# A change to a kernel

A Trainium2 kernel in raw Bass. Each change is traced through the code before it is run; then its result is given, and at the end why.

## The inputs

From the reference program:

~~~python
D_MODEL = 1024
BATCH = 1
SEQ = 256
DEPTH = 4
CTX_LEN = 256
GRID_W = 64
N_MIXERS = 3
WIDTH = D_MODEL
POOL_WINDOWS = (2, 4, 8, 16)
N_POOL_GROUPS = 4
POOL_GROUP = WIDTH // N_POOL_GROUPS
HEAD_DIM = 64
N_HEADS = WIDTH // HEAD_DIM
WIN_ROWS_MAX = 8
WIN_COLS = 16
CONV_WIDTH = 3
EPS = 1e-6
N_POOL_LAYERS = (DEPTH + 2) // 3
N_NA_LAYERS = (DEPTH + 1) // 3
N_CONV_LAYERS = DEPTH // 3
DEPTH_2 = 2
CHUNK = 64
D_HEAD = 64
QBLOCK = 128
ROPE_THETA = 10000.0
A_HEADS = 4
A_DV = 2 * D_HEAD
B_HEADS = 8
B_LOOKBACK = 8
B_BAND = (B_LOOKBACK + 1) * CHUNK
B_MAX_REL = 256
B_REL_SIZE = CHUNK + B_MAX_REL
C_HEADS = 4
C_DV = 2 * D_HEAD
N_BRANCH = 3
D_FF = 2816
A_QK = A_HEADS * 2 * D_HEAD
A_V = A_HEADS * A_DV
B_QKV = B_HEADS * D_HEAD
C_QK = C_HEADS * D_HEAD
C_V = C_HEADS * C_DV
SPLITS = (A_QK, A_QK, A_V, B_QKV, B_QKV, B_QKV, C_QK, C_QK, C_V, C_V, N_BRANCH * D_MODEL)
IN_COLS = sum(SPLITS)
_drawn_inputs = setup_inputs
def setup_inputs(seed=0):
    out = dict(first_inputs(seed))
    for name, value in second_inputs(seed + 1).items():
        if name != "x":
            out[name + "_2"] = value
    return out
def setup_inputs(seed=0):
    import zlib
    import numpy as np
    out = dict(_drawn_inputs(seed))
    spreads = {}
    factors = {'norm_g': 2.746,
     'na_rpb': 8.0,
     'conv_db': 8.0,
     'ffn1_norm_2': 3.905,
     'a_q_norm_2': 7.157,
     'a_k_norm_2': 6.998,
     'a_lambda_k1_2': 3.426,
     'a_subln_2': 13.165,
     'b_q_norm_2': 8.0,
     'b_k_norm_2': 8.0,
     'c_out_norm_2': 6.845,
     'ffn2_norm_2': 3.981,
     'b_rel_bias_2': 3.465}
    for name, (base, spread) in spreads.items():
        noise = np.random.default_rng([zlib.crc32(name.encode()), seed]).standard_normal(out[name].shape)
        drawn = base * np.exp(spread * noise) if base else spread * noise
        out[name] = __import__('jax').numpy.asarray(drawn.astype(out[name].dtype))
    for name, factor in factors.items():
        out[name] = (out[name] * factor).astype(out[name].dtype)
    return out
~~~

## The kernel

This version passes the check below. Parts that the changes do not touch are left out, as marked.

~~~python
from contextlib import ExitStack
import concourse.bass as bass
from concourse import mybir
F32 = mybir.dt.float32
F32R = mybir.dt.float32r
ALU = mybir.AluOpType
ACT = mybir.ActivationFunctionType
AX = mybir.AxisListType
P = 128
D = 1024
SEQ = 256
NT = SEQ // P
KC = D // P
EPS = 1e-6
DEPTH = 4
HD = 64
# ... lines 17 to 32 left out
ADA_ORDER = (0, 2, 1, 3) + tuple(range(4, DEPTH * ADA_COLS))
ADA_AT = {"p0_in": {5: 4, 7: 5, 9: 6, 11: 7, 13: 8, 15: 9},
          "na_in": {5: 10, 7: 11, 9: 12, 11: 13, 13: 14, 15: 15, 17: 16, 19: 17},
          "cv_in": {5: 18, 9: 19, 13: 20, 26: 21}, "p3_in": {5: 22, 11: 23}}
def ada_sent(stage, g):
    places = ADA_AT.get(stage, {})
# ... lines 39 to 42 left out
AQ, AK, AV, BQ, BK, BV, CQ, CK, CV, CG, GATES = 0, 512, 1024, 1536, 2048, 2560, 3072, 3328, 3584, 4096, 4608
# ... lines 44 to 53 left out
NA_UNITS = 16
# ... lines 55 to 69 left out
PLAN = [("p0_in", 16, 4), ("p0_grp", 2, 2), ("p0_out", 8, 2), ("na_in", 32, 8), ("na_out", 8, 2),
# ... lines 71 to 82 left out
def ada_of(stage, n):
    return {g - 4 * n: a for g, a in ADA_AT.get(stage, {}).items() if g // 4 == n}
class Signal:
    def __init__(self, sem, name, marks):
        self.sem, self.name, self.n, self.marks = sem, name, 0, marks
    def one(self, what):
        self.n += 1
        self.marks[self.name, what] = self.n
        return 1
    def count(self, what):
        return self.marks.get((self.name, what), 1)
def on(base, step, i):
    return base if i is None else i * step + base
def free(ap, dims, at=0):
# ... lines 97 to 102 stand in the diff
            return ctx.enter_context(nc.sbuf_tensor(name, shape, dt))
        def sem(name):
            return ctx.enter_context(nc.semaphore(name))
# ... lines 106 to 108 left out
        xt_hi = [sb("xt_hi", [P, KC, SEQ], F32R)]
        xt_lo = [sb("xt_lo", [P, KC, SEQ], F32R)]
# ... lines 111 to 115 left out
        pt = sb("pt", [P, 2048])
        ident = sb("ident", [P, P])
# ... lines 118 to 120 left out
        mods = sb("mods", [P, DEPTH * 24, 2])
        gains = sb("gains", [P, DEPTH, 2, KC])
        cond = sb("cond", [P, KC, 32])
# ... lines 124 to 133 left out
        xt_hi.append(nc.alloc_sbuf_tensor_at("xt_hi_ctx", [P, KC, SEQ], F32R, offset=where))
        xt_lo.append(nc.alloc_sbuf_tensor_at("xt_lo_ctx", [P, KC, SEQ], F32R, offset=where + KC * SEQ * 4))
        qk_hi = nc.alloc_sbuf_tensor_at("qk_hi", [P, 24, SEQ], F32R, offset=where)
        proj_r = nc.alloc_sbuf_tensor_at("proj_r", [P, NT * IN_COLS], F32R, offset=nc.lookup_mloc(proj).addr)
        ps = ctx.enter_context(nc.psum_tensor("ps", [P, 8, 512], F32))
        raw_in = [sem(f"raw_in{s}") for s in range(SLOTS)]
        ada_in = [[sem(f"ada_in{u}{k}") for k in range(4)] for u in range(2)]
        ada_used, ada_copied, ada_turned, ada_summed, ada_read = (
            sem(x) for x in ("ada_used", "ada_copied", "ada_turned", "ada_summed", "ada_read"))
        hi_done = sem("hi_done")
        lo_done = sem("lo_done")
        group_used = sem("group_used")
        acc_free = [sem("acc_free0"), sem("acc_free1")]
        param_in, x_in, ctx_in, const_in = sem("param_in"), sem("x_in"), sem("ctx_in"), sem("const_in")
        bias_in = [sem("bias_in0"), sem("bias_in1")]
        scratch_in, rel_in = sem("scratch_in"), sem("rel_in")
        bias_masked = sem("bias_masked")
# ... lines 151 to 156 stand in the diff
        def reads(b, i=None):
            return on(b // 2 + 2, 1, i)
# ... lines 159 to 162 left out
        def ada_slot(k, a):
            if ada_place(a):
                return proj[:, 8192 + k * 1024:8192 + (k + 1) * 1024]
            return (pt[:, 0:1024], pt[:, 1024:2048], bias[:, 2048:3072], free(proj[:, 0:1], [[1, 1024]], 14336))[k]
# ... lines 167 to 176 left out
        def na_out_bank(u):
            return 2 if u < NA_UNITS - 3 else 4
# ... lines 179 to 183 left out
        def turn_bank(key, t, u):
            if key == "p0":
# ... lines 186 to 191 left out
        def stage_before(stage):
            return PLAN[[p[0] for p in PLAN].index(stage) - 1][0]
        def hidden_buffer(j):
            return (1, 0, 1)[j // 4]
# ... lines 196 to 203 stand in the diff
            else:
                engine.wait_ge(pe_done, pe_s.count(("sum", stage, t, nb)))
# ... lines 206 to 220 left out
        def pj(col, n, width, t=None, at=0, p0=0, p1=P):
            base = proj[p0:p1, 0:1]
            if t is None:
                return free(base, [[width, NT], [1, n]], at + col)
            return free(base, [[1, n]], at + t * width + col)
        block = ctx.enter_context(nc.Block())
        @block.sync
        def _(sp):
# ... lines 229 to 237 left out
            def ada_weights(a):
                v = I["ada_w"][ADA_ORDER[a] // ADA_COLS].rearrange("(c p) n -> p c n", p=P)
                for k in range(4):
                    before = a - 2 if a <= ADA_FIRST else a - 1
                    if before >= 0:
                        sp.wait_ge(ada_used, 4 * before + k + 1)
# ... lines 244 to 246 left out
            def load_bias(hp):
                for h, t, rq in ((h, t, rq) for h in range(2) for t in range(NT) for rq in range(2)):
                    src = bass.AP(na_rows.tensor, (2 * hp + h) * RPB_HEAD + (7 - 2 * t - rq) * RPB_C + 15,
# ... lines 250 to 252 left out
            def narrow(w, blocks, nw, stage=None, prev=None, order=None):
                v = w.rearrange("(c p) n -> p c n", p=P)
                def groups(n0, n, i=None):
                    for j in range(n * 4):
                        b = on(n0 + j // 4, 2, i)
                        c = (j % 4) * 2
                        send(v[:, c:c + 2, bass.ds(b * nw, nw)], [[nw, 2], [1, nw]], i)
# ... lines 260 to 284 left out
            def wide(w, chunks):
                k = chunks // 8
                if k > 1:
                    with sp.Fori(0, k) as i:
                        for j in range(8):
                            send(w[bass.ds(i * 1024 + j * P, P), :], [[1, D]], i)
# ... lines 291 to 298 left out
            def tables_of(l, part):
                if part == 0:
                    for k, name in enumerate(("a_q_norm_2", "a_k_norm_2")):
                        send_table(head_gain[:, k, :], bass.AP(I[name].tensor, l * HD, [[0, P], [1, HD]]))
                    for k, name in enumerate(("b_q_norm_2", "b_k_norm_2")):
                        for p in (0, HD):
                            send_table(mix_cols[p:p + HD, k:k + 1], bass.AP(I[name].tensor, l * HD, [[1, HD], [1, 1]]))
# ... lines 306 to 395 left out
        def _(act):
            parts = [0]
            def split(n, i=None):
                for _ in range(n):
# ... lines 400 to 404 left out
                    act.activation(w_hi[:, g % SLOTS, :], raw[:, g % SLOTS, :],
                                   ACT.Copy).then_inc(hi_done, 1)
# ... lines 407 to 409 left out
            load(ident[:], I["ident"], param_in)
            for name, r, n in (("c", 0, 8), ("c_ctx", 8, 8), ("ffn1_norm_2", C_FFN1, 16), ("mix_norm_2", C_MIX, 16),
                               ("ffn2_norm_2", C_FFN2, 16), ("pool_scale", C_PSCALE, 16), ("conv_dw", C_DW, 24),
                               ("conv_db", C_DB, 8)):
                load(proj[r:r + n, 0:P], bass.AP(I[name].tensor, 0, [[P, n], [1, P]]), param_in)
            load(proj[0:96, P:2 * P], bass.AP(I["ada_b"].tensor, 0, [[P, 96], [1, P]]), param_in)
            load(proj[96:128, P:2 * P], bass.AP(I["norm_g"].tensor, 0, [[P, 32], [1, P]]), param_in)
            load(x_res[:], I["x"].rearrange("a (t p) d -> p (a t) d", p=P), x_in)
            act.wait_ge(dve_done, dve_s.count("cols"))
            act.activation(free(cond[:, 0:1, 0:1], [[1, 2], [32, KC]]), free(cols[:, 0:1], [[8, 2], [1, 8]], C_COND), ACT.Silu).then_inc(act_done, act_s.one("cond"))
# ... lines 420 to 438 left out
            def rows_normed(key, t):
                act.wait_ge(dve_done, dve_s.count(("rinv", key, t)))
                act.activation(pj(t * D, D, D, t=0), stream(t), ACT.Copy, scale=rstat[:, t:t + 1]).then_inc(act_done, act_s.one(("xn", key, t)))
# ... lines 442 to 444 left out
            def gained(key, t, u, l):
                n = KC // units_of(t)
                act.wait_ge(pe_done, pe_s.count(("tp", key, t, u)))
                for f in range(u * n, (u + 1) * n):
                    v = ps[:, turn_bank(key, t, u), (f % n) * P:(f % n + 1) * P]
                    last = act.activation(v, v, ACT.Identity, scale=gains[:, l, t // 2, f:f + 1],
                                          bias=mods[:, 24 * l + f, t // 2:t // 2 + 1])
                last.then_inc(act_done, act_s.one(("full", key, t, u)))
            def high_of_tile(key, t, prev=None, half=None, some=None, by_act=()):
                n = KC // units_of(t)
                for u in some or (range(units_of(t)) if half is None else units_of_half(t, half)):
# ... lines 456 to 460 left out
                    act.activation(xt_hi[t // 2][:, u * n:(u + 1) * n, (t % 2) * P:(t % 2 + 1) * P],
                                   ps[:, turn_bank(key, t, u), 0:n * P].rearrange("p (c n) -> p c n", c=n),
                                   ACT.Copy).then_inc(act_done, act_s.one(("xhi", key, t, u)))
            def high_of_normed(key, t, prev, gain, unit=None):
                for u in range(4) if unit is None else (unit,):
                    act.wait_ge(pe_done, pe_s.count(("tp", key, t, u)))
                    tile_free(prev, t)
                    for f in (2 * u, 2 * u + 1):
                        last = act.activation(xt_hi[0][:, f, t * P:(t + 1) * P], ps[:, turn_bank(key, t, u), (f % 2) * P:(f % 2 + 1) * P],
                                              ACT.Copy, scale=cols[:, gain + f:gain + f + 1])
                    last.then_inc(act_done, act_s.one(("xhi", key, t, u)))
            def after_gated(key, prev, tiles, k):
# ... lines 473 to 478 left out
                l = {"na": 1, "cv": 2, "p3": 3}[key]
# ... lines 480 to 502 left out
            def high_of_psum(key, s, n, slot0=0, last=None, first=0):
                for k in range(n):
                    act.wait_ge(pe_done, pe_s.count(("tp", key, s, k)))
                    if last is not None:
# ... lines 507 to 517 stand in the diff
                    if streams == 1 and n == 0:
                        split(1)
                        load(free(bias[:, 0:1], [[1, 2048]]), I["bands"], table_in)
                        load(free(qt[:, 0:1, 0:1], [[1, D]]), bass.AP(I["final_g"].tensor, 0, [[0, P], [1, D]]), final_gain_in)
# ... lines 522 to 524 left out
                    if n == 2 and streams > 1:
                        load(na_rows[:, 0:NA_HEADS * RPB_HEAD], bass.AP(I["na_rpb"].tensor, 0, [[0, GRID_W], [1, NA_HEADS * RPB_HEAD]]),
                             scratch_in)
                    if n >= 2:
                        act.wait_ge(group_used, g + 4 * n + 3 + 1)
                        for s in range(streams):
                            bk = 4 * s + 2 * ((b + n) % 2)
# ... lines 532 to 537 stand in the diff
                def high_of_z(s, k):
                    act.wait_ge(pe_done, pe_s.count(("tp", name + "z", s, k)))
                    act.wait_ge(group_used, end_of(name + "_grp") + 1)
                    for c in range(2):
                        f = 2 * k + c
                        last = act.activation(xt_hi[s][:, f, :], ps[:, 4 + k, c * SEQ:(c + 1) * SEQ], ACT.Copy,
                                              scale=cols[:, C_PSCALE + 8 * j + f:C_PSCALE + 8 * j + f + 1])
# ... lines 545 to 558 stand in the diff
            def na_high(k):
                act.wait_ge(pe_done, pe_s.count(("tp", "naq", 0, k)))
                act.activation(qk_hi[:, 2 * k:2 * k + 2, :], ps[:, NA_TURN_BANK[k], :].rearrange("p (c n) -> p c n", c=2),
                               ACT.Copy, scale=0.125 if k < 4 else 1.0).then_inc(act_done, act_s.one(("qk_hi", "na", k)))
            def na_z_high(k):
                act.wait_ge(dve_done, dve_s.count(("na_z", k)))
                act.wait_ge(group_used, end_of("na_in") + 1)
                act.activation(xt_hi[0][:, 2 * k:2 * k + 2, :], ps[:, NA_Z_BANK[k], :].rearrange("p (c n) -> p c n", c=2),
                               ACT.Copy).then_inc(act_done, act_s.one(("xhi", "naz", 0, k)))
# ... lines 568 to 572 left out
            def na_layer():
                for n in range(4):
                    split(4)
                for n in range(4):
                    split(1)
# ... lines 578 to 583 stand in the diff
                        if i >= 3:
                            act.wait_ge(pe_done, pe_s.count(("na_t", i - 3, 1)))
                        act.activation(na_rows_of(i, [[512, 2], [1, 256]], 256), ps[:, 4:6, 256:512],
                                       ACT.Copy).then_inc(act_done, act_s.one(("na_c", i)))
                    if 1 <= i <= NA_UNITS:
# ... lines 589 to 597 left out
                    if i == NA_UNITS:
                        na_z_high(0)
                    if i >= 2:
                        u = i - 2
                        act.wait_ge(pe_done, pe_s.count(("na_t", u, 1)))
                        if u >= 2:
                            act.wait_ge(pe_done, pe_s.count(("na_out", u - 2)))
                        act.activation(pt[:, (u % 2) * 1024 + 512:(u % 2) * 1024 + 1024], ps[:, 7, :],
                                       ACT.Copy).then_inc(act_done, act_s.one(("na_pt", u, 1)))
                        if i == NA_UNITS:
# ... lines 608 to 615 left out
                for t in range(NT):
                    for h in range(4):
                        v = pj(4 * D - SEQ + h * HD, HD, NA_COLS, t=t)
                        r = NA_INV + 24 + 4 * t + h
                        last = act.activation(v, v, ACT.Copy, scale=rstat[:, r:r + 1])
                last.then_inc(act_done, act_s.one(("na_g", 3)))
# ... lines 622 to 628 stand in the diff
                    act.wait_ge(pe_done, pe_s.count(("tp", "cvz", 0, k)))
                    act.wait_ge(dve_done, dve_s.count("cv_pad"))
                    act.activation(free(proj[:, 0:1], [[ZT_ROW, 2], [1, SEQ]], ZT + 2 * k * ZT_ROW + 1),
                                   ps[:, CV_Z_BANK[k], :].rearrange("p (c n) -> p c n", c=2), ACT.Copy).then_inc(act_done, act_s.one(("zt", k)))
                def high_of_p(k):
                    act.wait_ge(dve_done, dve_s.count(("full", "cvp", 0, k)))
                    act.activation(xt_hi[1][:, 2 * k:2 * k + 2, :], ps[:, CV_P_BANK[k], :].rearrange("p (c n) -> p c n", c=2),
# ... lines 636 to 641 stand in the diff
                    if n == 7:
                        high_of_p(0)
                        high_of_p(1)
                        split(2)
                    if n in (5, 7):
# ... lines 647 to 653 stand in the diff
                split(1)
            def ffn(name, l):
                stage = f"{name}_in{l}"
                g, b = G0[stage], B0[stage]
                late = (name, l) == ("f1", 0)
                def pair(n, i=None, ahead=0):
                    split(4 - ahead, i)
                    act.wait_ge(group_used, on(g + 8 * n + 3 + 1, 8, i))
                    rows = pj(0, FF, FF)[:, :, bass.ds(on(n * 512, 512, i), 512)]
# ... lines 663 to 670 left out
                def high_of_hidden(j):
# ... lines 672 to 676 left out
                    act.activation(xt_hi[hidden_buffer(j)][:, 2 * (j % 4):2 * (j % 4) + 2, :], ps[:, 4 + j % 4, :].rearrange(
                        "p (c n) -> p c n", c=2), ACT.Copy).then_inc(act_done, act_s.one(("xhi", key, 0, j)))
# ... lines 679 to 700 left out
            def mix(l):
# ... lines 702 to 716 left out
                def turned(k):
                    act.wait_ge(pe_done, pe_s.count(("tp", f"q{l}", 0, k)))
                    chunk = MIX_TURNS[k][1]
                    act.activation(qt[:, chunk:chunk + 2, :], ps[:, 4 + k % 2, :].rearrange("p (c n) -> p c n", c=2),
                                   ACT.Copy, scale=0.125 if k >= 2 else 1.0).then_inc(act_done, act_s.one(("qt", l, k)))
# ... lines 722 to 732 left out
                def probabilities(i):
# ... lines 734 to 736 left out
                    act.activation(pt[:, (i % 2) * 768:(i % 2) * 768 + 384], ps[:, 6, 0:384],
                                   ACT.Copy).then_inc(act_done, act_s.one(("apt0", l, i)))
# ... lines 739 to 743 left out
                def y_high(br):
                    _, bank, hi, _ = MIX_Y[br]
                    for k in range(2):
                        act.wait_ge(pe_done, pe_s.count(("tp", f"y{br}{l}", 0, k)))
                        for c in range(2):
                            f = 2 * k + c
                            scale = mix_cols[:, 6:7] if br == 0 else mix_cols[:, 2 + f:3 + f]
                            last = act.activation(qk_hi[:, hi + f, :], ps[:, bank + k, c * SEQ:(c + 1) * SEQ], ACT.Copy, scale=scale)
                        last.then_inc(act_done, act_s.one(("xhi", f"y{br}{l}", 0, k)))
                def b_high(i):
                    act.wait_ge(pe_done, pe_s.count(("ao", l, i)))
                    act.activation(qk_hi[:, MIX_Y[1][2] + i - 4, :], ps[:, 7, 0:SEQ],
                                   ACT.Copy).then_inc(act_done, act_s.one(("xhi", f"y1{l}", 0, i - 4)))
# ... lines 757 to 802 left out
                for k in range(4):
                    act.wait_ge(pe_done, pe_s.count(("tp", f"m{l}", 0, k)))
                    act.wait_ge(group_used, end_of(stage) + 1)
                    act.activation(xt_hi[0][:, 2 * k:2 * k + 2, :], ps[:, MERGED_BANK[k], :].rearrange("p (c n) -> p c n", c=2),
                                   ACT.Copy).then_inc(act_done, act_s.one(("xhi", f"m{l}", 0, k)))
# ... lines 808 to 815 left out
                high_of_tile("p0", t, half=0)
# ... lines 817 to 820 left out
                high_of_tile("p0", t, half=0)
            split(2)
            for t in range(2 * NT):
                high_of_tile("p0", t, half=1)
# ... lines 825 to 886 left out
        def _(pe):
            held, turned = {}, set()
            def read_out(bank):
                if bank in held:
                    reader, what = held.pop(bank)
                    pe.wait_ge(reader.sem, reader.count(what))
# ... lines 893 to 903 left out
            def ada_products(a, bank):
                for k in range(4):
                    pe.wait_ge(ada_in[ada_place(a)][k], ada_loads(a))
                    for c in range(2):
                        m = 2 * k + c
                        p0 = (m % 4) * 32
                        last = pe.matmul(ps[p0:p0 + 32, bank, :], cond[:, m, :], ada_slot(k, a)[:, c * 512:(c + 1) * 512],
                                         start=m < 4, stop=m >= 4)
                    last.then_inc(ada_used, 1)
# ... lines 913 to 960 left out
            def one_block(b, g, nw, tiles, i=None, ada={}, after=None, ctx_key=None, between=None):
                pe.wait_ge(acc_free[(b - 2) % 2], reads(b - 2, i))
                for k in range(4):
                    if after is not None and k == (0 if len(tiles) > NT else 1):
                        pe.wait_ge(ada_read, after + 1)
                    s = weights(g + k, i)
                    bank = bank_of(b - 1, 3)
                    if k in ada:
                        if len(tiles) > NT:
                            pe.wait_ge(acc_free[(b - 1) % 2], reads(b - 1))
                        if min(ada) < k:
                            pe.wait_ge(ada_read, ada[k])
# ... lines 973 to 991 left out
            def turn_half(t, half):
                pe.wait_ge(dve_done, dve_s.count(("xn", "p0", t)))
                turn_units("p0", t, units_of_half(t, half))
            def start():
                def part(t, k):
                    s = weights(k) if t == 0 else k
                    if t < 2 or k % 2 == 0:
                        pe.wait_ge(dve_done, dve_s.count(("xt", "p0", t, k if t < 2 else k // 2)))
# ... lines 1000 to 1010 left out
                pe.wait_ge(ada_read, 2)
# ... lines 1012 to 1020 left out
                read_out(bank_of(0, 2))
# ... lines 1022 to 1024 left out
                read_out(bank_of(0, 3))
# ... lines 1026 to 1028 left out
                pe.wait_ge(ada_read, ADA_FIRST)
# ... lines 1030 to 1035 left out
                read_out(2)
                read_out(3)
            def blocks(stage, n, nw, key, tiles=(0, 1)):
                g, b = G0[stage], B0[stage]
                ada = [ada_of(stage, j) for j in range(n)]
                after = [max(ada[j].values(), default=None) for j in range(n)]
# ... lines 1042 to 1045 left out
                if len(tiles) > 2:
                    for bank in range(4, 8):
                        read_out(bank)
                one_block(b + 1, g + 4, nw, tiles, ada=ada[1])
                if n >= 6 and stage not in ADA_AT:
# ... lines 1051 to 1082 left out
            def turn(key, s, k, src, reader, first=0, bank=None):
                if bank is None:
                    bank = 4 + (k + first) % 4
                read_out(bank)
                for c in range(2):
                    for t in range(NT):
# ... lines 1089 to 1104 stand in the diff
                bi = B0[name + "_in"]
                if l:
                    pe.wait_ge(table_in, 16)
                    pe.wait_ge(ada_read, DEPTH * ADA_COLS)
                else:
                    pe.wait_ge(const_in, 64)
                    pe.wait_ge(ada_read, max(ADA_AT["p0_in"].values()) + 1)
                for s in range(streams):
                    for k in range(4):
                        bank = 4 + k
                        if streams > 1 and s == 0 and k in (0, 2):
                            pe.wait_ge(acc_free[(bi + 2 + k // 2) % 2], reads(bi + 2 + k // 2))
                        read_out(bank)
# ... lines 1118 to 1125 left out
                        held[bank] = (dve_s, ("xt", name + "d", s, k))
                g, b = G0[name + "_grp"], B0[name + "_grp"]
                for h in range(2):
                    s = weights(g + h)
                    pe.wait_ge(acc_free[(bi + 2 + h) % 2], reads(bi + 2 + h))
                    for t in tiles:
                        if t % 2 == 0:
                            pe.wait_ge(dve_done, dve_s.count(("xt", name + "d", t // 2, 2 * h + 1)))
                        if t == NT and h == 0:
                            for bank in range(4, 8):
                                read_out(bank)
# ... lines 1137 to 1143 left out
                    turn(name + "z", s, k, lambda t, c: pj((2 * k + c) * P, P, POOL_COLS, t=t, at=s * 2 * POOL_COLS),
                         (dve_s, ("xt", name + "z", s, k)))
# ... lines 1146 to 1152 stand in the diff
                go, bo = G0[name + "_out"], B0[name + "_out"]
                read_out(0)
                read_out(1)
# ... lines 1156 to 1165 left out
                for k in range(4):
                    out_group(k, (0, 1))
                    if streams > 1:
# ... lines 1169 to 1176 stand in the diff
                    for k in range(4):
                        out_group(k, (2, 3))
                last_chunks(name + "_out", name + "z", 4, 8, (2, 3, 0, 1)[-2 * streams:], lambda k: k, "na" if streams > 1 else "f10")
            def na_turn(k):
# ... lines 1181 to 1184 left out
                turn("naq", 0, k, src, (dve_s, ("qk_lo", "na", k)), bank=NA_TURN_BANK[k])
            def na_scores(u):
                hp, at = u // 2, (u % 2) * P
                read_out(4)
                read_out(5)
# ... lines 1190 to 1197 left out
                held[4] = held[5] = (dve_s, ("na_l", u))
            def na_turned(u):
                for c in range(2):
                    pe.wait_ge(act_done, act_s.count(("na_e", u, c)))
                    read_out(6 + c)
                    for k in range(4):
                        last = pe.transpose(ps[:, 6 + c, k * P:(k + 1) * P], na_rows_of(u, [[1, P]], c * 512 + k * P), ident[:])
                    last.then_inc(pe_done, pe_s.one(("na_t", u, c)))
                    held[6 + c] = ((act_s if c else dve_s), ("na_pt", u, c))
            def na_values(u):
# ... lines 1208 to 1210 left out
                read_out(bank)
                for k in range(4):
                    for c in range(2):
# ... lines 1214 to 1219 left out
                        last = pe.matmul(ps[c * HD:(c + 1) * HD, bank, 0:P], v, pt[:, o:o + P], start=k == 0, stop=k == 3)
                last.then_inc(pe_done, pe_s.one(("na_out", u)))
                held[bank] = (dve_s, ("na_o", u))
            def na_layer():
                g, b = G0["na_in"], B0["na_in"]
                first_block("na_in", 512, "na", turns={(1, 2): 2, (1, 3): 3})
                for j in range(1, 5):
                    one_block(b + j, g + 4 * j, 512, (0, 1, 2, 3), ada=ada_of("na_in", j),
                              after=max(ada_of("na_in", j - 1).values(), default=None), ctx_key="na" if j == 1 else None)
# ... lines 1229 to 1235 left out
                pe.wait_ge(ada_read, max(ADA_AT["na_in"].values()) + 1)
# ... lines 1237 to 1246 left out
                def out_group(k):
                    if k == 0:
                        for n in (6, 7):
                            pe.wait_ge(acc_free[(b + n) % 2], reads(b + n))
                        read_out(2)
                        read_out(3)
                    go, bo = G0["na_out"], B0["na_out"]
# ... lines 1254 to 1261 left out
                def turn_gate(k):
                    reader = dve_s if k < 3 else act_s
                    pe.wait_ge(reader.sem, reader.count(("na_g", k)))
# ... lines 1265 to 1273 left out
                for i in range(NA_UNITS + 2):
                    if i < NA_UNITS:
                        if i == 0:
                            for k in (0, 4, 8):
                                pe.wait_ge(dve_done, dve_s.count(("qk_lo", "na", k)))
                        if i % 4 == 0 and i:
                            k = i // 4
                            for n in (k, 4 + k, 8 + k):
                                pe.wait_ge(dve_done, dve_s.count(("qk_lo", "na", n)))
# ... lines 1283 to 1285 left out
                    if i == NA_UNITS:
# ... lines 1287 to 1290 left out
                    if i == NA_UNITS + 1:
# ... lines 1292 to 1300 left out
                out_group(1)
                na_values(NA_UNITS - 1)
                out_group(2)
# ... lines 1304 to 1310 stand in the diff
                def block(n):
                    one_block(b + n, g + 4 * n, 512, (0, 1), ada=ada_of("cv_in", n),
                              after=max(ada_of("cv_in", n - 1).values(), default=None), between=between.get(n))
# ... lines 1314 to 1317 left out
                    pe.wait_ge(dve_done, dve_s.count(("cv_p", k // 2)))
                    turn("cvp", 0, k, lambda t, c: pj((2 * k + c) * P, P, NA_COLS, t=t), (dve_s, ("xt", "cvp", 0, k)), bank=CV_P_BANK[k])
                between = {2: lambda: (turn_z(0), turn_z(1)), 4: lambda: (turn_z(2), turn_z(3)), 7: lambda: (turn_p(0), turn_p(1))}
# ... lines 1321 to 1327 stand in the diff
                for k in range(4):
                    s = weights(go + k)
                    if k % 2 == 0:
# ... lines 1331 to 1339 left out
                last_chunks("cv_out", "cvp", 4, 8, (0, 1), lambda k: k, "p3", 1)
            def ffn(name, l):
                blocks(f"{name}_in{l}", 2 * FF_PAIRS, 512, f"{name}{l}")
                key, stage = f"{name}h{l}", f"{name}_down{l}"
                g, b = G0[stage], B0[stage]
                gi, bi = G0[f"{name}_in{l}"] + 8 * FF_PAIRS, B0[f"{name}_in{l}"] + 2 * FF_PAIRS
# ... lines 1346 to 1386 left out
            def mix(l):
# ... lines 1388 to 1406 left out
                def scores(i):
                    for k in {0: range(4), 4: range(4, 8), 8: (8, 9)}.get(i, ()):
                        reader = act_s if k < 4 else dve_s
                        pe.wait_ge(reader.sem, reader.count(("qt", l, k)))
                    read_out(4)
                    read_out(5)
# ... lines 1413 to 1424 left out
                    held[4] = held[5] = (dve_s, ("al", l, i))
                def probabilities(i):
                    pe.wait_ge(dve_done, dve_s.count(("aj", l, i)))
                    for c in range(1 if i < 4 else 2):
                        read_out(6 + c)
                        for k in range(3):
                            last = pe.transpose(ps[:, 6 + c, k * P:(k + 1) * P], mix_rows_of(i, [[1, P]], c, k * P), ident[:])
                        last.then_inc(pe_done, pe_s.one(("at", l, i, c)))
                        held[6 + c] = ((dve_s if c else act_s), (f"apt{c}", l, i))
                def values(i):
                    if i in (0, 4, 8):
                        n = {0: 4, 4: 5, 8: 7}[i]
                        pe.wait_ge(acc_free[(b + n) % 2], reads(b + n))
                    if i < MIX_SOFT:
                        pe.wait_ge(act_done, act_s.count(("apt0", l, i)))
                        if i >= 4:
                            pe.wait_ge(dve_done, dve_s.count(("apt1", l, i)))
                    else:
                        pe.wait_ge(dve_done, dve_s.count(("al", l, i)))
                    read_out(7)
                    if 4 <= i < MIX_SOFT:
                        for t in range(NT):
                            for kt in range(t + 1):
                                for c in range(2):
                                    e = (i % 2) * 768 + c * 384 + (t + kt) * P
                                    last = pe.matmul(ps[c * HD:(c + 1) * HD, 7, t * P:(t + 1) * P],
                                                     pj(BV + (2 * (i - 4) + c) * HD, HD, IN_COLS, t=kt), pt[:, e:e + P],
                                                     start=kt == 0, stop=kt == t)
                        last.then_inc(pe_done, pe_s.one(("ao", l, i)))
                        held[7] = (dve_s, ("xt", f"y1{l}", 0, i - 4))
                        return
                    for c in range(1 if i < 4 else 2):
                        col = AV + i * P if i < 4 else CV + (2 * (i - 8) + c) * P
                        for t in range(NT):
                            for kt in range(t + 1):
                                e = (i % 2) * 768 + c * 384 + (t + kt) * P
                                w = pt[:, e:e + P] if i < MIX_SOFT else full[:, e:e + P]
                                o = (c * 2 + t) * P
                                last = pe.matmul(ps[:, 7, o:o + P], w, pj(col, P, IN_COLS, t=kt), start=kt == 0, stop=kt == t)
                    last.then_inc(pe_done, pe_s.one(("ao", l, i)))
                    held[7] = (dve_s, ("aout", l, i))
                def turn_y(br):
                    col, ready = {0: (AQ, ("y", l, 0)), 2: (BQ, ("y", l, 2))}[br]
# ... lines 1468 to 1537 left out
            pe.transpose(ps[:, 4, 112:240], proj[:, P:2 * P], ident[:]).then_inc(pe_done, pe_s.one("cols"))
# ... lines 1539 to 1549 left out
        def _(dve):
# ... lines 1551 to 1561 left out
            def ada_copy(a, bank):
                dve.wait_ge(ada_used, 4 * a + 4)
                dve.tensor_copy(ada_rows, ps[:, bank, :]).then_inc(ada_copied, 1)
            def ada_sum(a, bank):
# ... lines 1566 to 1570 left out
                dve.tensor_tensor(mods[:, to:to + 4, 0:n], ada_sums[:, :, 0:n],
                                  free(cols[:, 0:1], [[1, 4], [0, n]], C_ADAB + to), ALU.add).then_inc(ada_read, 1)
            def ada_beside(stage, n):
                for a in ada_of(stage, n).values():
                    ada_block(a, bank_of(B0[stage] + n - 1, 3))
            def layer_gains(l):
                dve.wait_ge(ada_read, ADA_COLS * l + 4)
                for c in range(2 if l < 2 else 1):
                    dve.scalar_tensor_tensor(
                        out=gains[:, l, c, :], in0=mods[:, 24 * l + 8:24 * l + 16, c], scalar=1.0,
                        in1=cols[:, C_NORMG + 8 * l:C_NORMG + 8 * l + 8], op0=ALU.add, op1=ALU.mult).then_inc(dve_done, dve_s.one(("gains", l, c)))
                dve.wait_ge(dve_done, dve_s.count(("gains", l, 1 if l < 2 else 0)))
            def first_gains(half):
                dve.wait_ge(ada_read, 2 * half + 2)
                at = 4 * half
                for c in range(2):
                    dve.scalar_tensor_tensor(
                        out=gains[:, 0, c, at:at + 4], in0=mods[:, 8 + at:12 + at, c], scalar=1.0, in1=cols[:, C_NORMG + at:C_NORMG + at + 4],
# ... lines 1589 to 1604 left out
            def scaled_tile(key, t, scale, shift, half=None):
                n = KC // units_of(t)
# ... lines 1607 to 1616 left out
            def full_units(key, t, units, scale, shift):
                n = KC // units_of(t)
# ... lines 1619 to 1638 left out
            def modulated(l):
                return (lambda s, f: gains[:, l, s, f:f + 1]), (lambda s, f: mods[:, 24 * l + f, s:s + 1])
# ... lines 1641 to 1653 left out
            def bank_of(b, t):
                return 2 * (b % 2) + t % 2 + 4 * (t // 2)
# ... lines 1656 to 1662 stand in the diff
                dve.wait_ge(dve_done, dve_s.count(("gated", stage, t, nb)))
                r = stream(t)[:, nb * 512:(nb + 1) * 512]
# ... lines 1665 to 1678 left out
            def after_gated(key, prev, gate, tiles, how):
                for t in (2, 3, 0)[-(tiles - 1):]:
                    gated_sum(prev, gate, t, 0)
                    gated_sum(prev, gate, t, 1)
                    sum_of_squares(key, t)
                    root_inverted(key, t)
                gated_sum(prev, gate, 1, 0)
                scaled_tile(key, 0, *how, half=0)
                gated_sum(prev, gate, 1, 1)
# ... lines 1688 to 1712 left out
            def pool_layer(name, l, j, streams):
                g, b = G0[name + "_in"], B0[name + "_in"]
                for n in range(4):
                    ada_beside(name + "_in", n)
                    if n < 2:
                        dve.wait_ge(group_used, g + 4 * n + 3 + 1)
                        for s in range(streams):
                            last = dve.tensor_copy(pj(n * 512, 512, POOL_COLS, at=s * 2 * POOL_COLS), pair_of(b + n, s))
                        last.then_inc(acc_free[(b + n) % 2], 1)
                for s in range(streams):
                    low_of_psum(name + "d", s, 4)
                g2, b2 = G0[name + "_grp"], B0[name + "_grp"]
                for h in range(2):
                    dve.wait_ge(group_used, g2 + h + 1)
                    dve.wait_ge(acc_free[(b + 2 + h) % 2], reads(b + 2 + h))
                    for s in range(streams):
# ... lines 1729 to 1732 left out
                for s in range(streams):
# ... lines 1734 to 1742 left out
            def na_layer():
                g, b = G0["na_in"], B0["na_in"]
                for n in range(6):
                    ada_beside("na_in", n)
                    if n == 5:
                        for k in NA_EARLY:
                            low_of_qk("na", k, 0.125 if k < 4 else 1.0)
# ... lines 1750 to 1754 left out
                def values(u):
                    dve.wait_ge(pe_done, pe_s.count(("na_out", u)))
                    dve.tensor_copy(pj((u // 4) * SEQ + (u % 2) * P, P, NA_COLS, t=(u // 2) % 2),
                                    ps[:, na_out_bank(u), 0:P]).then_inc(dve_done, dve_s.one(("na_o", u)))
                def turned(u):
                    dve.wait_ge(pe_done, pe_s.count(("na_t", u, 0)))
                    if u >= 2:
                        dve.wait_ge(pe_done, pe_s.count(("na_out", u - 2)))
                    dve.tensor_copy(pt[:, (u % 2) * 1024:(u % 2) * 1024 + 512], ps[:, 6, :]).then_inc(dve_done, dve_s.one(("na_pt", u, 0)))
# ... lines 1764 to 1775 left out
                def gate_scaled(k):
# ... lines 1777 to 1779 left out
                    for t in range(NT):
                        o = 3 * D + k * SEQ + t * NA_COLS
                        gate = free(proj[:, 0:1], [[HD, 4], [1, HD]], o)
# ... lines 1783 to 1947 left out
            def mix(l):
# ... lines 1949 to 2070 left out
                def probabilities(i):
# ... lines 2072 to 2074 left out
                    dve.tensor_copy(pt[:, (i % 2) * 768 + 384:(i % 2) * 768 + 768], ps[:, 7, 0:384]).then_inc(dve_done, dve_s.one(("apt1", l, i)))
# ... lines 2076 to 2168 left out
            scaled_tile("p0", 0, *modulated(0), half=0)
            scaled_tile("p0", 1, *modulated(0), half=0)
# ... lines 2171 to 2175 left out
            low_of_tile("p0", 2, 0, 4)
            full_units("p0", 3, (0,), *modulated(0))
            ada_copy(3, 3)
            low_of_tile("p0", 3, 0, 4)
# ... lines 2180 to 2182 left out
                scaled_tile("p0", t, *modulated(0), half=1)
# ... lines 2184 to 2288 left out
~~~

## The check

Each version is built for the chip and then run in the instruction-level simulator with its race detector on. The run must end, and the outputs must be finite and agree with the reference within bounds. A version can fail by a data race, a semaphore race, a deadlock, NaN or inf, wrong values, a read of memory that it has not written, or a refusal by the build. The simulator fills memory that was never written with NaN and refuses most reads of bytes that still belong to an earlier tile.

## Change 1, to the kernel above

~~~diff
--- before.py
+++ after.py
@@ -97,6 +97,7 @@
     return bass.AP(ap.tensor, ap.offset + at, [list(ap.ap[0])] + [list(d) for d in dims])
 def program(nc, I, out, marks):
     na_rows = nc.dram_tensor("na_rows", (GRID_W, NA_ROW), F32, kind="Internal").ap()
+    gate_scratch = nc.dram_tensor("gate_scratch", (DEPTH, 2, D), F32, kind="Internal").ap()
     rel_rows = nc.dram_tensor("rel_rows", (LAYERS, P, REL_PITCH), F32, kind="Internal").ap()
     with ExitStack() as ctx:
         def sb(name, shape, dt=F32):
@@ -151,6 +152,7 @@
         table_in = sem("table_in")
         final_gain_in = sem("final_gain_in")
         decay_in = sem("decay_in")
+        gate_kept, gate_in = sem("gate_kept"), sem("gate_in")
         out_done = sem("out_done")
         pe_done, act_done, dve_done = sem("pe_done"), sem("act_done"), sem("dve_done")
         pe_s, act_s, dve_s = (Signal(x, n, marks) for x, n in ((pe_done, "pe"), (act_done, "act"), (dve_done, "dve")))
@@ -196,8 +198,8 @@
         def hidden_ready(engine, name, l, j):
             b = B0[f"{name}_in{l}"] + (2 * (j // 2) + 1 if j < 2 * FF_PAIRS else 2 * FF_PAIRS)
             engine.wait_ge(acc_free[b % 2], reads(b))
-        def gate_bank(key, s, nb):
-            return nb if key[0] == "p" and s == 0 else 4 + nb
+        def gates_in(key, s):
+            return 16 * (("p0", 0), ("p0", 1), ("na", 0), ("cv", 0), ("p3", 0)).index((key, s)) + 16
         def sum_made(engine, stage, t, nb):
             if t == 1 and nb == 1:
                 engine.wait_ge(group_used, end_of(stage) + 1)
@@ -507,11 +509,18 @@
                         act.wait_ge(group_used, last + 1)
                     act.activation(xt_hi[s][:, slot0 + 2 * k:slot0 + 2 * k + 2, :], ps[:, 4 + (k + first) % 4, :].rearrange(
                         "p (c n) -> p c n", c=2), ACT.Copy).then_inc(act_done, act_s.one(("xhi", key, s, k)))
-            def gate_rows(key, s=0):
-                for nb in range(2):
-                    act.wait_ge(pe_done, pe_s.count(("gate", key, s, nb)))
-                    o = s * 1024 + nb * 512
-                    act.activation(pt[:, o:o + 512], ps[:, gate_bank(key, s, nb), :], ACT.Copy).then_inc(act_done, act_s.one(("gate", key, s, nb)))
+            def gates_kept(l, streams=1):
+                act.wait_ge(ada_read, (6, 12, 18, 24)[l])
+                for s in range(streams):
+                    act.dma_start(bass.AP(gate_scratch.tensor, (2 * l + s) * D, [[1, P], [P, KC]]),
+                                  mods[:, 24 * l + 16:24 * l + 24, s:s + 1], allow_slow_non_contiguous=True).then_inc(gate_kept, 16)
+            def gate_rows(key, l, s=0):
+                act.wait_ge(gate_kept, gates_in(key, s))
+                if key == "na":
+                    act.wait_ge(pe_done, pe_s.count(("na_out", NA_UNITS - 2)))
+                else:
+                    act.wait_ge(ada_used, 4 * max(ADA_AT[key + "_in"].values()) + s + 1)
+                act.dma_start(pt[:, s * D:(s + 1) * D], bass.AP(gate_scratch.tensor, (2 * l + s) * D, [[0, P], [1, D]])).then_inc(gate_in, 16)
             def pool_layer(name, j, streams):
                 g, b = G0[name + "_in"], B0[name + "_in"]
                 for n in range(4):
@@ -532,6 +541,7 @@
                             ins = act.activation(pj(D + (n - 2) * 512, 512, POOL_COLS, at=s * 2 * POOL_COLS),
                                                  ps[:, bk:bk + 2, :], ACT.Silu)
                         ins.then_inc(acc_free[(b + n) % 2], 1)
+                gates_kept(3 * j, streams)
                 for s in range(streams):
                     high_of_psum(name + "d", s, 4, last=end_of(name + "_in"))
                 split(2)
@@ -545,14 +555,14 @@
                     last.then_inc(act_done, act_s.one(("xhi", name + "z", s, k)))
                 high_of_z(0, 0)
                 high_of_z(0, 1)
-                gate_rows(name, 0)
+                gate_rows(name, 3 * j, 0)
                 high_of_z(0, 2)
                 high_of_z(0, 3)
                 if streams > 1:
                     split(1)
                     for k in range(4):
                         high_of_z(1, k)
-                    gate_rows(name, 1)
+                    gate_rows(name, 3 * j, 1)
                     split(3)
                 else:
                     split(4)
@@ -578,6 +588,7 @@
                     if n < 3:
                         na_high(NA_EARLY[2 * n])
                         na_high(NA_EARLY[2 * n + 1])
+                gates_kept(1)
                 for i in range(NA_UNITS + 2):
                     if i < NA_UNITS:
                         act.wait_ge(pe_done, pe_s.count(("na_s", i)))
@@ -622,7 +633,7 @@
                 na_z_high(2)
                 na_z_high(3)
                 split(1)
-                gate_rows("na")
+                gate_rows("na", 1)
             def conv_layer():
                 g, b = G0["cv_in"], B0["cv_in"]
                 def turned_z(k):
@@ -636,6 +647,8 @@
                                    ACT.Copy).then_inc(act_done, act_s.one(("xhi", "cvp", 0, k)))
                 for n in range(8):
                     split(4)
+                    if n == 0:
+                        gates_kept(2)
                     if n in (2, 4):
                         turned_z(n - 2)
                         turned_z(n - 1)
@@ -647,7 +660,7 @@
                         act.wait_ge(group_used, g + 4 * n + 3 + 1)
                         act.activation(pj(CV_ORDER[n] * 512, 512, NA_COLS), ps[:, 2 * ((b + n) % 2):2 * ((b + n) % 2) + 2, :],
                                        ACT.Silu).then_inc(acc_free[(b + n) % 2], 1)
-                gate_rows("cv")
+                gate_rows("cv", 2)
                 split(1)
                 high_of_p(2)
                 high_of_p(3)
@@ -1089,16 +1102,6 @@
                         last = pe.transpose(ps[:, bank, c * SEQ + t * P:c * SEQ + (t + 1) * P], src(t, c), ident[:])
                 last.then_inc(pe_done, pe_s.one(("tp", key, s, k)))
                 held[bank] = reader
-            def gates(key, l, s=0):
-                for nb in range(2):
-                    bank = gate_bank(key, s, nb)
-                    read_out(bank)
-                    for c in range(4):
-                        col = mods[:, 24 * l + 16 + nb * 4 + c, s:s + 1]
-                        last = pe.matmul(ps[:, bank, c * P:(c + 1) * P], free(col, [[0, P]]), ident[:],
-                                         start=True, stop=True)
-                    last.then_inc(pe_done, pe_s.one(("gate", key, s, nb)))
-                    held[bank] = (act_s, ("gate", key, s, nb))
             def pool_layer(name, l, streams):
                 tiles = range(2 * streams)
                 blocks(name + "_in", 4, 512, name, tiles)
@@ -1146,7 +1149,6 @@
                 pe.wait_ge(acc_free[b % 2], reads(b))
                 turn_z(0, 0)
                 turn_z(0, 1)
-                gates(name, l)
                 pe.wait_ge(acc_free[(b + 1) % 2], reads(b + 1))
                 turn_z(0, 2)
                 turn_z(0, 3)
@@ -1169,8 +1171,6 @@
                         if k < 2:
                             turn_z(1, 2 * k)
                             turn_z(1, 2 * k + 1)
-                        if k == 2:
-                            gates(name, l, 1)
                 if streams > 1:
                     for bank in range(4, 8):
                         read_out(bank)
@@ -1304,7 +1304,6 @@
                 turn_gate(2)
                 turn_gate(3)
                 out_group(3)
-                gates("na", 1)
                 last_chunks("na_out", "naz", 4, 8, (0, 1), lambda k: k, "cv")
             def conv_layer():
                 g, b = G0["cv_in"], B0["cv_in"]
@@ -1321,7 +1320,6 @@
                 first_block("cv_in", 512, "cv")
                 for n in range(1, 8):
                     block(n)
-                gates("cv", 2)
                 go, bo = G0["cv_out"], B0["cv_out"]
                 for n in (6, 7):
                     pe.wait_ge(acc_free[(b + n) % 2], reads(b + n))
@@ -1656,7 +1654,7 @@
             def gated_sum(stage, key, t, nb):
                 sum_made(dve, stage, t, nb)
                 if t in (0, 2) and nb == 0:
-                    dve.wait_ge(act_done, act_s.count(("gate", key, t // 2, 1)))
+                    dve.wait_ge(gate_in, gates_in(key, t // 2))
                 v = ps[:, bank_of(B0[stage] + nb, t), :]
                 o = (t // 2) * 1024 + nb * 512
                 dve.tensor_tensor(v, v, pt[:, o:o + 512], ALU.mult).then_inc(dve_done, dve_s.one(("gated", stage, t, nb)))
~~~

### Trace

1. Hunks in order.
 - New DRAM tensor `gate_scratch` (4, 2, 1024).
 - New semaphores `gate_kept`, `gate_in`.
 - `gate_bank` becomes `gates_in`, giving the thresholds 16, 32, 48, 64, 80.
 - ACT's `gate_rows` copy from PSUM becomes a store `gates_kept` (mods to DRAM) and a broadcast load into `pt`.
 - Calls of `gates_kept`: `pool_layer` after its n loop, `na_layer` before its unit loop, `conv_layer` at n == 0. The calls of `gate_rows` gain a layer index.
 - PE loses `gates` and its five calls (banks 0, 1 for p0 stream 0 and for p3; 4, 5 otherwise).
 - DVE's `gated_sum` waits on `gate_in` instead of on `act_done`.

2. Is the address right? The store puts `mods[p, 24l+16+c, s]` at `(2l+s)*1024 + p + 128c`. The old matmul put column c, partition p at row position `c*P + p` of its half, so the orders agree. The load uses `[[0, P], [1, D]]`, which copies those 1024 values to every partition. Largest offset: l=3, s=0 is 6144, plus 1023, inside 8192. The values are the same.

3. Are the mods written? `ADA_ORDER` begins 0, 2, 1, 3, 4, 5, with six columns of four chunks per layer. Chunks 16 to 23 of layer 0 are a = 4, 5, needing `ada_read` of 6. Layers 1 to 3 need 12, 18, 24. The waits `(6, 12, 18, 24)[l]` match.
   Can they be reached? p0_in carries a = 4 to 9, na_in reaches 11 at g 7 (block 1), all of na_in ends at 17, and p3_in carries 22 and 23 by g 11. Each is produced by PE and DVE in blocks that ACT has already split by the time it waits. At cv n == 0 the value 18 dates from na_in. No cycle appears in the printed lines.

4. Store operand. The source slice is [128, 8, 1] and the destination pattern is [128, 8]; both hold 1024 elements. The source steps partitions in dim 0 only, and DMA may write DRAM. Each run is 4 bytes, so about 1024 descriptors over 16 engines, far below 65,535. `allow_slow_non_contiguous=True` names the non-contiguous case. Whether the builder objects to the extra unit dimension is not settled by the Trainium skill; it remains a small open risk.

5. Is `pt` free when the load writes it? `pt[:, 0:1024]` and `pt[:, 1024:2048]` are ada slots k = 0 and 1.
 - p0: the wait is `4*9 + s + 1`, 37 or 38, so products k = 0 (or 1) of a = 9 have finished reading.
 - cv: 4*21+1 = 85. p3: 4*23+1 = 93. Both cover the last product on k = 0.
 - na: unit 14 uses `(14 % 2)*1024 = 0`, and `na_out` of 14 is awaited; unit 15 lies at 1024 and is not touched.
   The next ada load over `pt` is SP's, and its placement is in left-out lines. The old copy occupied the same bytes until the same gated sums, so the end of their lifetime has not moved.

6. Removed PE waits. `gates` performed `read_out` of its banks and left `held` for ACT. In the pool layer, `acc_free[b % 2]` and `acc_free[(b + 1) % 2]` are still awaited before the output groups, and `read_out(0)`, `read_out(1)` now simply find no gate entry. For na and cv, entries of banks 4 and 5 now stay in `held` until the next `read_out`. Nothing printed loses its guard.

7. DVE on `gate_in`. For p0, `after_gated` runs t = 2 first: wait 32, which is the full total of both loads. Then t = 0 waits 16, already met by both complete. The na load is issued after PE has consumed na data, itself later than those DVE waits; 48, 64, 80 then each have one load outstanding. This semaphore closes.

8. ACT on `gate_kept`. With `streams == 2`, `gates_kept(0, 2)` issues two stores back to back, each `.then_inc(gate_kept, 16)`, with no wait between them. Next on that semaphore is `gate_rows("p0", 0, 0)` with `wait_ge(gate_kept, 16)`. Is 16 only reachable by the first store? The Trainium skill's DMA page says a DMA's 16 is made of separate +1s from up to 16 engines that finish independently. Two DMAs in flight on one semaphore can therefore fill a threshold between them before the first has landed.
   Here the slowest non-unit dim is 128 partitions on both sides, so k = 16. Ten increments from stream 0 plus six from stream 1 meet the wait while six engines' shares of stream 0 are still unwritten.

9. Does anything between the stores and the wait close this? ACT runs `high_of_psum`, `split(2)`, `high_of_z(0, 0)` and `(0, 1)`; their waits are on `pe_done`, `group_used` and the like, none on `gate_kept`. They make a long delay but no ordering. Both stores are on ACT's queue, and completion there is not FIFO. So the wait at 16 is ambiguous in the code itself, whatever the timing.

10. The other `gate_kept` waits. 32 is the whole total, met before na's store is issued, since ACT passes `gate_rows("p0", 0, 1)` first. 48, 64 and 80 each have a single store outstanding. Only p0 stream 0 is affected.

11. Weighing. Addresses, values, lifetimes of `pt` and progress hold in the printed lines. The fault met first is the wait at 16 on `gate_kept` with two stores of 16 outstanding; a stale or unordered read of `gate_scratch` in DRAM would be its consequence. The race detector should report the ambiguous wait. The alternatives are a data-race report of the same cause, or acceptance if same-queue stores are taken as ordered. Forecast: a semaphore race in the p0 layer.

Verdict before the run: it fails with a semaphore race (chance of passing: 22 in 100).

### Result

The version failed with a semaphore race.

~~~text
SemaphoreRace: Activation (I-2198) waits for semaphore $138 gate_kept >= 16, which can be met by Activation (I-2159) (incremented it to 16) and also by Activation (I-2160) (incremented it to 32): on hardware the wait may pass after either.
~~~

## Trying a fix

Step 8 found it: I-2159 and I-2160 are the two stores of `gates_kept(0, 2)`, and I-2198 is the p0 wait at 16. The repair tried here awaits both, 32. DVE's stream-0 wait on `gate_in` has the same slip; `gates_in` serves both.

~~~diff
--- before.py
+++ after.py
@@ -200,5 +200,5 @@
             engine.wait_ge(acc_free[b % 2], reads(b))
         def gates_in(key, s):
-            return 16 * (("p0", 0), ("p0", 1), ("na", 0), ("cv", 0), ("p3", 0)).index((key, s)) + 16
+            return 16 * max((("p0", 0), ("p0", 1), ("na", 0), ("cv", 0), ("p3", 0)).index((key, s)), 1) + 16
         def sum_made(engine, stage, t, nb):
             if t == 1 and nb == 1:
~~~

Both p0 streams now wait for 32, the whole sum of two stores or two loads; 48, 64 and 80 stay. ACT issues both stores before its first wait, and DVE already waited for 32 first, so no cycle is added. The remaining risk is a hidden fault: the lifetime of `pt` against SP's next ada load, or a bank guard lost with `gates`, both resting on left-out lines. A pass is likelier than not. Chance of passing: 77 in 100.

The patched version passed the check.

The pass confirms that waiting for both p0 stores removes the reported race; the patched version was not run on a chip. The patch cures the fault. It gives up starting stream 0's load while stream 1's store is in flight; one semaphore per stream in `gates_kept` would keep that. The "same slip" on `gate_in` is no slip: `for t in (2, 3, 0)` puts 32 before 16, so both loads have landed.

## Why change 1 failed

A wait below the total of the DMAs in flight names none of them: by the Trainium skill's DMA page each DMA's 16 is a sum of separate +1s from engines that finish independently. Before the change no DMA carried the gates: ACT's copy waited on `pe_done` and DVE on `act_done`. On a chip the broadcast load could fetch parts of `gate_scratch` not yet written, the stale reads that the page reports from such sharing.

The trace in hindsight. Steps 8 and 9 decided it, and they hold. Recounted: `4*9 + s + 1` gives 37 and 38; cv gives 85 and p3 93; the largest scratch offset is 6144 + 1023 = 7167 of 8192. Step 5 left SP's next load over `pt` to left-out lines. The pass settles, for the simulator, step 4's doubt about the unit dimension and step 5's about `pt`, since the patched version changes only the p0 stream-0 threshold and leaves the store and the waits that guard `pt` alone. Step 7's reading of `gate_in` is sound for the counts, 32 being the full total of p0's loads, but its later wait at 16 was not run past the first error.

To carry over. When a change puts several DMAs on one semaphore, list how many are in flight at each wait: a threshold below the outstanding total does not say which of them has landed, even on one issuing queue. Wait for the full total, give each its own semaphore, or issue the later DMA only after the wait on the earlier one has passed.
